# Transformer block: gated linear attention, softmax attention, feed-forward and RMS norms

A Trainium2 kernel in Tile, and a series of changes to it. Each change is traced through the code, then its result is given.

The kernel expresses its work as Python generators whose engine operations Plan emits by estimated clocks, while wait, fire, take and give keys order the streams and count buffers. Weights arrive by DMA as raw tiles and are split into a rounded F32R high part and a low remainder, so projections sum three TensorE products in PSUM; larger products use precomputed block sums. The gated linear attention computes the level products in PSUM, copies or masks each level into attn in SBUF, and multiplies attn with the values. Softmax attention runs six pairs of heads, reading scores from PSUM with VectorE and exponentiating on ScalarE. Tile derives the semaphores from emission order, and rotating tags such as "slot", "big" and the PSUM tags bound the memory.

## The kernel

This version passes the check below. Parts that the changes do not touch are left out, as marked.

~~~python
import math
from contextlib import ExitStack
import numpy as np
import concourse.bass as bass
import concourse.tile as tile
from concourse import mybir
from concourse._compat import with_exitstack
F32 = mybir.dt.float32
F32R = mybir.dt.float32r
I32 = mybir.dt.int32
AF = mybir.ActivationFunctionType
OP = mybir.AluOpType
AX = mybir.AxisListType
S = 512
D = 1024
KT = D // 128
NT = S // 128
NB = S // 128
EPS = 1e-6
BIG = 1e30
LEVELS = (64, 32, 16, 8, 4, 2, 1)
KBS = ((2,), (1, 3), (0,))
KO = (3, 4, 0, 1, 2, 5, 6, 7)
TAU = 1.0 / 16.0
LC, LT, LW, LN, WARM = 1.0, 0.5, 1.0, 0.0, 9
SWITCH = 0.2
BIGS, SLOTS, WPAIRS = 25, 52, 5
NC = 4
O_ORDER = (0, 1, 3, 5, 2, 4, 6)
PRODUCTS = ((0, "X", True, ((0, 0),)), (1, "Y", True, ((0, 0),)), (3, "Z", True, ((1, 1),)), (5, "Z", False, ((0, 1),)),
            (2, "X", False, ((0, 1),)), (4, "X", False, ((1, 1),)), (6, "X", False, ((1, 0),)))
class Op:
    def __init__(self, eng, method, args, kw):
        self.eng, self.method, self.args, self.kw = eng, method, args, kw
        self.out = args[0]
        outs = [args[0]]
        inner = [a for a in list(args[1:]) + [v for k, v in kw.items() if k != "accum_out"] if isinstance(a, bass.AP)]
        if kw.get("accum_out") is not None:
            outs.append(kw["accum_out"])
        if method == "tensor_tensor_reduce":
            outs.append(inner.pop())
        self.outs = [o.tensor.name for o in outs]
        self.ins = [a.tensor.name for a in inner] + (self.outs if "accum_op" in kw else [])
        n = 1
        for c in args[0].shape[1:]:
            n *= c
        self.mode = None
        if eng == "tensor":
            self.mode = inner[-1].shape[0] in (32, 64), args[0].shape[0] in (32, 64)
            wide, long = inner[-1].dtype == F32, max(n, 250) / 2400
            if method != "matmul":
                self.cost = 0.109
            elif wide and inner[-1].shape[0] == 32:
                self.cost = 0.031
            elif wide:
                self.cost = 0.002 + max(n / 600, 0.21) / (1 + (args[0].shape[0] == 64))
            elif inner[-1].shape[0] == 64:
                self.cost = max(n / 2260, 0.12) / 2
            else:
                self.cost = 0.0135 + long
        elif eng == "scalar":
            few = sum(a.shape[-1] == 1 and n > 4 for a in inner) + ("accum_out" in kw)
            self.cost = 0.09 + n / 1200 + 0.093 * few
        elif eng == "vector":
            many = method in ("tensor_scalar", "tensor_copy") and all(a.space == bass.MemoryType.SB for a in inner)
            rate = 0.52 if many else 6.25 if method == "reciprocal" else 1.04
            if method == "tensor_reduce":
                n = 512
            self.cost = 0.075 + n * rate / 1000
        elif eng == "gpsimd":
            self.cost = 0.15 + n * (0.9 if method == "memset" else 2.1) / 1000
        if method == "dma_start":
            self.cost = 0.9 if "accum_op" in kw else 0.06
            self.rate = 170e3 if "accum_op" in kw else 320e3
            self.size = 4 * n * args[0].shape[0]
class Engine:
    def __init__(self, name):
        self.name = name
    def __getattr__(self, method):
        return lambda *args, **kw: Op(self.name, method, args, kw)
class Any:
    def __init__(self, *ops, late=None):
        self.ops = ops
        self.late = late or {}
PE, ACT, DVE, POOL, SP = (Engine(n) for n in ("tensor", "scalar", "vector", "gpsimd", "sync"))
class Plan:
    LAT = 0.12
    def __init__(self, nc, resources):
        self.nc = nc
        self.clock = dict(tensor=0.0, scalar=0.0, vector=0.0, gpsimd=0.0, sync=0.0, dge=0.0, dma=0.0)
        self.ready = {}
        self.done = {}
        self.free = {k: [0.0] * n for k, n in resources.items()}
        self.streams = []
        self.now = 0.0
        self.mode = None
    def spawn(self, gen, prio=0):
        self.streams.append(dict(gen=gen, prio=prio, item=None, at=self.now, sent=None, n=len(self.streams)))
    def fire(self, key, t=None):
        self.done[key] = self.now if t is None else t
    def give(self, res):
        self.free[res].append(self.now)
    def start(self, op, at):
        return max([self.clock[op.eng], at] + [self.ready.get(n, 0.0) for n in op.ins])
    def issue(self, op, at):
        getattr(getattr(self.nc, op.eng), op.method)(*op.args, **op.kw)
        t = self.start(op, at)
        end = t + op.cost
        if op.mode:
            end += SWITCH * (self.mode not in (None, op.mode))
            self.mode = op.mode
        self.clock[op.eng] = end
        if op.method == "dma_start":
            if "accum_op" in op.kw:
                self.clock["dma"] = max(self.clock["dma"], end + 1.0) + op.size / op.rate
                end = self.clock["dma"] + 3.0
            else:
                self.clock["dge"] = max(self.clock["dge"], t) + 0.47
                self.clock["dma"] = max(self.clock["dma"], self.clock["dge"] + 0.65) + op.size / op.rate
                end = self.clock["dma"] + 2.0
        for n in op.outs:
            self.ready[n] = max(self.ready.get(n, 0.0), end + self.LAT)
        return end
    def best(self, st):
        def end(o):
            return self.start(o, st["at"]) + o.cost + st["item"].late.get(o.eng, 0.0)
        return min(st["item"].ops, key=end) if isinstance(st["item"], Any) else st["item"]
    def run(self):
        while self.streams:
            cand, moved = None, False
            for st in list(self.streams):
                while True:
# ... lines 133 to 141 left out
                    if isinstance(it, tuple):
# ... lines 143 to 145 left out
                        elif kind == "delay":
                            st["at"] += key
                        elif kind == "wait":
                            if key not in self.done:
                                break
# ... lines 151 to 165 left out
            if cand is None:
                if moved:
                    continue
                if self.streams:
                    raise RuntimeError("streams wait for ever")
                return
            t, _, _, st, o = cand
            end = 0.0
            for x in o if isinstance(o, list) else [o]:
                end = max(end, self.issue(x, t))
            st["item"], st["sent"] = None, end
@with_exitstack
def hybrid_block_kernel(ctx: ExitStack, tc: tile.TileContext, xT_d, x_d, w0_d, wv_d, wqk_d, wo_d, w1_d, w2_d,
                        nw_d, ba_d, wa2_d, gw_d, fw_d, rb_d, oh_d, cst_d, lm_d, out_d):
    nc = tc.nc
    consts = ctx.enter_context(tc.tile_pool(name="consts", bufs=1))
    wp = ctx.enter_context(tc.tile_pool(name="wp", bufs=BIGS))
    sp = ctx.enter_context(tc.tile_pool(name="sp", bufs=1))
    dr = ctx.enter_context(tc.tile_pool(name="dr", bufs=1, space=bass.MemoryType.DRAM))
    ps = ctx.enter_context(tc.tile_pool(name="ps", bufs=2, space=bass.MemoryType.PSUM))
    ctx.enter_context(tc.manual_schedule())
    BANKS = dict(mm=2, s=2, pt=2, o=1, g=1)
    plan = Plan(nc, dict(BANKS, raw=3, rawv=5, rawo=8, w=WPAIRS, big=BIGS, raw2=3, part=5, lev=4, xp=2))
    spawn, fire, give = plan.spawn, plan.fire, plan.give
    late = dict(copy=LC, tt=LT)
    def slot(name, dt=F32, shape=(128, 512)):
        return sp.tile(list(shape), dt, name=name, tag="slot", bufs=SLOTS)
    def big(name, dt=F32, shape=(128, 1024)):
        return wp.tile(list(shape), dt, name=name, tag="big", bufs=BIGS)
    def small(name, shape):
        return sp.tile(list(shape), F32, name=name, tag="small_" + "_".join(map(str, shape)), bufs=16 if shape[1] <= 2 else 3)
    def bank(tag, name):
        return ps.tile([128, 512], F32, name=name, tag=tag, bufs=BANKS[tag])
    def f32(ap):
        return ap.bitcast(F32)
    def copy(out, src):
        return Any(ACT.activation(out, src, AF.Copy), DVE.tensor_copy(out, src), late=dict(vector=late["copy"]))
    def tt(out, a, b, op, dve=None):
        return Any(DVE.tensor_tensor(out, a, b, op=op), POOL.tensor_tensor(out, a, b, op=op),
                   late=dict(vector=late["tt"] if dve is None else dve))
    nw = consts.tile([128, 2, KT], F32)
    nw2 = consts.tile([128, KT], F32)
    nnw = consts.tile([128, KT], F32)
    hsel = consts.tile([128, 4], F32)
    bav = consts.tile([128, 1], F32)
    ones = consts.tile([128, 128], F32)
    eps = consts.tile([128, 1], F32)
    rstd = consts.tile([128, NT], F32)
    nrstd = consts.tile([128, NT], F32)
# ... lines 215 to 221 left out
    tab = dr.tile([12, 640], F32, name="tab")
# ... lines 223 to 228 left out
    VB = {}
    raws = {}
    def piece(key, src, n=1024):
        pieces.append((key, src, n))
    def fetch():
        for key, src, n in pieces:
# ... lines 235 to 238 left out
            if key[0] == "x3":
                x3[key[1:]] = slot("x3")
                yield SP.dma_start(x3[key[1:]], src)
                continue
            if key == "o":
                yield from fetch_o()
                continue
            if key == "v":
                yield from fetch_v()
                continue
            yield ("take", "raw")
            yield ("take", "big")
            raw = raws[key] = big("wraw")
            yield SP.dma_start(raw[:, :n], src)
            fire(("raw", key))
    def parts(key, src, n=1024):
        yield ("take", "w")
        yield ("take", "big")
        yield ("take", "big")
        hi = big("wh", F32R)
        lo = big("wl", F32R)
        loaded[key] = (hi, lo)
        if key[0] == units[0]:
            for c in (slice(0, 512), slice(512, 1024)):
                yield ACT.activation(hi[:, c], src[:, c], AF.Copy)
            for c in (slice(0, 512), slice(512, 1024)):
                yield DVE.tensor_tensor(lo[:, c], src[:, c], f32(hi[:, c]), op=OP.subtract)
            fire(("w", key))
            return
        if key == ("0", 0):
            for c in (slice(0, 272), slice(272, n)):
                yield DVE.tensor_copy(hi[:, c], src[:, c])
        else:
            yield ACT.activation(hi[:, :n], src[:, :n], AF.Copy)
        fire(("wh", key))
        yield DVE.tensor_tensor(lo[:, :n], src[:, :n], f32(hi[:, :n]), op=OP.subtract)
        fire(("w", key))
    def give_w():
        give("w")
        give("big")
        give("big")
    def cut():
        for key, src, n in pieces:
# ... lines 282 to 285 left out
                yield ("prio", 3)
                continue
            if key == "o":
                yield from cut_o()
                continue
            yield ("wait", ("raw", key))
            yield from parts(key, raws.pop(key), n)
            give("raw")
            give("big")
    def v_plus(n, ip, t, q):
        yield POOL.dma_start(t, wv_d[q[1], 2 * q[0] + ip], accum_op=OP.add)
        VB[n, ip] = t
        fire(("vB", n, ip))
    def fetch_v():
        for n, q, more in ((0, (0, 0), None), (1, (1, 0), None), (3, (0, 0), (0, 1)), (5, (1, 1), None), (4, (0, 1), (1, 1))):
            for ip in range(2):
                yield ("take", "rawv")
                yield ("take", "big")
                VB[n, ip] = t = big("wraw")
                yield SP.dma_start(t, wv_d[q[1], 2 * q[0] + ip])
                if more:
                    spawn(v_plus(n, ip, t, more), 3)
                else:
                    fire(("vB", n, ip))
    def cut_v():
        for n, *_ in PRODUCTS:
            if n == 2:
                yield ("prio", 0.8)
            for ip in range(2):
                yield ("wait", ("vB", n, ip))
                t = VB[n, ip]
                yield from parts(("v", n, ip), t)
# ... lines 318 to 322 left out
    def x_sums():
        def block(t, m):
            return t[:, m * 256:(m + 1) * 256]
        def parts_of(n, src, scaled=True):
            yield ("take", "xp")
            yield ("take", "big")
# ... lines 329 to 339 left out
            fire(("xs", n))
        yield ("wait", ("xl", 7))
        yield ("take", "big")
        s = big("xs")
# ... lines 344 to 361 left out
        give("big")
    def o_plus(n, ip, t, qs):
        for q in qs:
            yield POOL.dma_start(t, wo_d[q[0], q[1], ip], accum_op=OP.add)
        VB["o", n, ip] = t
        fire(("oB", n, ip))
    def fetch_x3():
        for t in range(NT):
            if t % 2 == 0:
                yield ("wait", ("qk", 4 + t // 2))
            for half in range(2):
                x3[t, half] = slot("x3")
                yield SP.dma_start(x3[t, half], x_d[t * 128:(t + 1) * 128, half * 512:half * 512 + 512])
                fire(("x3", t, half))
    def fetch_o():
        for n, q, more in ((0, (0, 0), None), (1, (1, 0), None), (5, (1, 1), None), (4, (0, 1), ((1, 1),))):
            for ip in range(2):
                yield ("take", "rawo")
                yield ("take", "big")
                VB["o", n, ip] = t = big("wraw")
                yield SP.dma_start(t, wo_d[q[0], q[1], ip])
                if more:
                    spawn(o_plus(n, ip, t, more), 3)
                else:
                    fire(("oB", n, ip))
    def cut_o():
        for n in O_ORDER:
            if n == 6:
                yield ("prio", 0.4)
            for ip in range(2):
                yield ("wait", ("oB", n, ip))
                t = VB["o", n, ip]
                yield from parts(("o", n, ip), t)
                if n in (0, 3, 2):
                    m, q = {0: (3, (0, 1)), 3: (2, (1, 1)), 2: (6, (1, 0))}[n]
                    spawn(o_plus(m, ip, t, (q,)), 3)
                else:
                    give("rawo")
                    give("big")
            fire(("o cut", n))
    XS = {}
    units = [(i, c) for c in range(NC) for i in (1, 2)]
    quads = {}
    B = {}
    def quad_d(u, q, ip):
        return (w1_d if u[0] == 1 else w2_d)[u[1], q[0], q[1], ip]
# ... lines 408 to 422 left out
    def give_raw():
        give("big")
        give("raw2")
    def sums_ff(u, ip):
        def plus(t, q):
            yield POOL.dma_start(t, quad_d(u, q, ip), accum_op=OP.add)
        def add(a, b):
            yield DVE.tensor_tensor(a, a, b, op=OP.add)
        def made(n, t):
            B[u, n, ip] = t
            fire(("B", u, n, ip))
        def done(n):
            yield ("wait", ("cut", u, n, ip))
        def loaded_(n):
            yield ("wait", ("quad", u, n, ip))
            return quads[u, n, ip]
# ... lines 439 to 487 left out
    def give_after(u, n, ip):
        def stream():
            yield ("wait", ("cut", u, n, ip))
            give_raw()
        spawn(stream(), 0)
    def fewer():
        for _ in range(2):
            yield ("take", "w")
    def cut_ff():
        for u in units:
            for o, (n, *_) in enumerate(PRODUCTS):
# ... lines 499 to 507 left out
                for ip in range(2):
                    yield ("wait", ("B", u, n, ip))
                    yield from parts((u, n, ip), B[u, n, ip])
                    fire(("cut", u, n, ip))
                    if n in (1, 4, 6):
                        give_raw()
    def scaled_x(k):
        yield ("wait", ("x", k))
        for c in (slice(0, 256), slice(256, 512)) if k == 0 else (slice(0, 512),):
            yield ACT.activation(xh[k][:, c], xT[k][:, c], AF.Copy, scale=nw[:, 0, k:k + 1])
        fire(("xh", k))
        if k == 0:
            yield ("wait", ("wh", ("0", 0)))
        yield DVE.scalar_tensor_tensor(xl[k], xT[k], nw[:, 0, k:k + 1], f32(xh[k]), op0=OP.mult, op1=OP.subtract)
        fire(("xl", k))
        sq = ssx if k == 0 else slot("sq")
        if k:
            yield ("wait", ("ssx", k - 1))
        yield ACT.activation(sq, xT[k], AF.Square)
        if k:
            yield DVE.tensor_tensor(ssx, ssx, sq, op=OP.add)
        fire(("ssx", k))
    def newton(y, m, t):
        yield DVE.tensor_tensor(t, y, y, op=OP.mult)
        yield DVE.scalar_tensor_tensor(t, t, -0.5, m, op0=OP.mult, op1=OP.mult)
        yield DVE.scalar_tensor_tensor(y, t, 1.5, y, op0=OP.add, op1=OP.mult)
    def rsqrt(y, m, t):
        yield ACT.activation(y, m, AF.Ln)
        yield ACT.activation(y, y, AF.Exp, scale=-0.5)
        yield from newton(y, m, t)
    def load_small():
        yield ("wait", ("xh", 1))
        for t, d in ((cst, cst_d[:, 0:512]), (smask, cst_d[:, 512:1024]), (hsel, cst_d[:, 1024:1028]), (rb[:34, :12], rb_d),
                     (bav, ba_d), (wa2[:16], wa2_d)):
            yield POOL.dma_start(t, d)
        for i in range(2):
            yield POOL.dma_start(oneh[i][:34], oh_d[:, i * 320:(i + 1) * 320])
        fire("consts")
        spawn(bias_table(oneh), 1)
        yield POOL.dma_start(lmask, lm_d)
        yield POOL.dma_start(gw, bass.AP(tensor=gw_d.tensor, offset=gw_d.offset, ap=[[0, 128], [1, 256]]))
    def row_scale():
        yield ("wait", "first6")
        yield ("wait", ("ssx", KT - 1))
        yield ("take", "mm")
        yield ("take", "mm")
        rsp = bank("mm", "rsp")
        yield [PE.matmul(rsp[:, 2 * t:2 * t + 2], ssx[:, t * 128:(t + 1) * 128], ones[:, :2], start=True, stop=True)
               for t in range(NT)]
# ... lines 557 to 577 left out
    def bias_table(oneh):
        yield ("wait", "R")
        for i in range(2):
            yield ("take", "s")
            vt = bank("s", "vt")
            yield PE.matmul(vt[:, :320], rb, oneh[i], start=True, stop=True)
            vals = slot("vals", shape=(12, 320))
            yield DVE.tensor_copy(vals, vt[:12, :320])
            give("s")
            yield POOL.dma_start(tab[:, i * 320:(i + 1) * 320], vals)
        fire("tab")
# ... lines 589 to 591 left out
    G = {}
    gated = [0, 0]
    mf, mh, ml = [None] * 4, [None] * 4, [None] * 4
    MS = {}
    def mix_out(k, src, res):
        i = KO.index(k)
        m = i % 4
        lo_, hi_ = src[:, :256], src[:, 256:]
        def parts_of(n, s):
            hi, lo = (x[m] for x in MS[n])
            yield ACT.activation(hi, s, AF.Copy)
            yield DVE.tensor_tensor(lo, s, f32(hi), op=OP.subtract)
            fire(("m", n, m))
        def blocks(n):
            if n in (2, 3):
                MS[n] = []
                for _ in range(2):
                    yield ("take", "big")
                    t = big("ms", F32R)
                    MS[n].append([t[:, j * 256:(j + 1) * 256] for j in range(4)])
            elif n not in MS:
                MS[n] = [[t[:, j] for t in [slot("ms", F32R, (128, 2, 256)) for _ in range(2)] for j in range(2)] for _ in range(2)]
        if i < 4:
            mf[m] = slot("mf")
            yield ACT.activation(mf[m], src, AF.Copy)
            give(res)
            fire(("mf", m))
            yield from blocks(0)
            yield from parts_of(0, mf[m][:, :256])
            yield ("prio", 2)
            yield ("wait", "late mix")
            yield from blocks(4)
            s = slot("md")[:, :256]
            yield DVE.tensor_tensor(s, mf[m][:, :256], mf[m][:, 256:], op=OP.subtract)
            yield from parts_of(4, s)
            return
        mh[m] = slot("mh", F32R)
        ml[m] = slot("ml", F32R)
        yield ACT.activation(mh[m], src, AF.Copy)
        fire(("m", 1, m))
        yield DVE.tensor_tensor(ml[m], src, f32(mh[m]), op=OP.subtract)
        fire(("m", 6, m))
        yield ("wait", ("mf", m))
        if m == 0:
            for n in (3, 2):
                yield from blocks(n)
            fire("late mix")
        else:
            yield ("wait", "late mix")
        yield from blocks(5)
        if m < 3:
            yield ("prio", 2)
        t = slot("md", shape=(128, 2, 256))
        s, f = t[:, 0], t[:, 1]
        yield DVE.tensor_tensor(s, mf[m][:, 256:], hi_, op=OP.subtract)
        yield from parts_of(3, s)
        yield DVE.tensor_tensor(s, s, mf[m][:, :256], op=OP.subtract)
        yield DVE.tensor_tensor(f, s, lo_, op=OP.add)
        give(res)
        yield from parts_of(5, f)
        yield from parts_of(2, s)
# ... lines 653 to 657 left out
    def first():
        for k in range(KT):
            yield ("wait", ("xh", k))
            yield ("wait", ("wh", ("0", k)))
            wh, wl = loaded.pop(("0", k))
            for i, (xx, ww) in enumerate(((xh[k], wh), (xl[k], wh), (xh[k], wl))):
                if i:
                    yield ("wait", (("xl", k), ("w", ("0", k)))[i - 1])
                kw = dict(start=(k == 0 and i == 0), stop=(k == KT - 1 and i == 2))
                yield ([PE.matmul(acc_v[t][:, :272], xx[:, t * 128:(t + 1) * 128], ww[:, :272], **kw) for t in range(NT)]
# ... lines 668 to 672 left out
    def gla():
# ... lines 674 to 712 left out
        for h in range(4):
            yield POOL.memset(attn[h], 0.0)
        for l0 in range(0, len(LEVELS), 2):
            pair = list(enumerate(LEVELS))[l0:l0 + 2]
            for li, _ in pair:
                yield ("wait", ("lev", li))
            lp = []
            for r in ("s", "s", "pt", "pt"):
                yield ("take", r)
                lp.append(bank(r, "lp"))
            ops = []
            for i, (li, L) in enumerate(pair):
                kq = lev.pop(li)
                for n in range(NB):
                    for h in range(4):
                        c = kq[32 * h:32 * h + 32, n * 128:(n + 1) * 128]
                        o = lp[h][:, i * 256 + n * 64:i * 256 + (n + 1) * 64]
                        ops.append(PE.matmul(o.rearrange("p (m l) -> p m l", l=L), c,
                                             c.rearrange("p (m l) -> p m l", l=2 * L)[:, :, L:], start=True, stop=True))
            yield ops
            for i, (li, L) in enumerate(pair):
                give("lev")
                m = 64 // L
                mk = lmask[:, li, :].rearrange("p (m l) -> p m l", l=L)[:, None, :, :].to_broadcast([128, NB, m, L])
                for h, r in enumerate(("s", "s", "pt", "pt")):
                    o4 = attn[h].rearrange("p n (m l) -> p n m l", l=2 * L)[:, :, :, L:]
                    src = lp[h][:, i * 256:i * 256 + 256].rearrange("p (n m l) -> p n m l", n=NB, l=L)
                    if L >= 32:
                        for j in range(m):
                            rows = slice(2 * L * j, 2 * L * j + L)
                            yield ACT.activation(o4[rows, :, j], src[rows, :, j], AF.Copy)
                    else:
                        yield DVE.copy_predicated(o4, mk, src)
                    if li == pair[-1][0]:
                        give(r)
        fire("attn")
        yield ("wait", "carry")
        eq, dv, smk = st["gla"]
        oB = [slot(f"oB{i}", shape=(128, 2, 256)) for i in range(2)]
        ops, op_ = [], []
        for i in range(2):
            yield ("take", "pt")
            op_.append(bank("pt", "op"))
        for n in range(1, NB):
            ops.append(PE.matmul(op_[n // 2][:, n % 2 * 256:n % 2 * 256 + 256], eq[:, n * 128:(n + 1) * 128], smk[n - 1],
                                 start=n < 3, stop=False, skip_group_check=True))
        for n in range(NB):
            for h in range(4):
                for c in (0, 64):
                    ops.append(PE.matmul(op_[n // 2][c:c + 64, n % 2 * 256 + h * 64:n % 2 * 256 + (h + 1) * 64],
                                         attn[h][:, n, c:c + 64], vB[n // 2][:, n % 2, h * 64:(h + 1) * 64],
                                         start=False, stop=h == 3, skip_group_check=True))
        yield ops
        for i in range(2):
            yield DVE.tensor_tensor(oB[i].rearrange("p t c -> p (t c)"), op_[i], dv[i].rearrange("p t c -> p (t c)"), op=OP.add)
            give("pt")
        yield ("wait", "G")
        for i in range(2):
# ... lines 771 to 773 left out
            yield ACT.activation(sq, of, AF.Square)
            m8, y8, t8 = (small(x, (128, 8)) for x in ("m8", "y8", "t8"))
            yield DVE.tensor_reduce(m8, sq.rearrange("p (g v) -> p g v", v=64), axis=AX.X, op=OP.add)
            yield DVE.tensor_scalar(m8, m8, 1.0 / 64.0, EPS, op0=OP.mult, op1=OP.add)
            yield from rsqrt(y8, m8, t8)
            yield DVE.tensor_tensor(ov, ov, y8[:, :, None].to_broadcast([128, 8, 64]), op=OP.mult)
            yield DVE.tensor_tensor(oB[i], oB[i], G[i], op=OP.mult)
        for f in range(2):
# ... lines 782 to 850 left out
    def attention():
        yield ("wait", "tab")
        yield ("wait", "attn")
        for p in range(6):
            nb = []
            for e in range(2):
                nb.append(slot("nb"))
                yield SP.dma_start(nb[e], bass.AP(tensor=tab.tensor, offset=tab.offset + (2 * p + e) * 640, ap=[[1, 128], [1, 512]]))
            yield ("wait", ("qk", p))
            (qh, ql), (kh, kl) = st[p]
            P = []
            for e in range(2):
                A0, A1, A2 = slot("P0"), slot("P1"), slot("P2", shape=(128, 256))
                P.append([A1[:, 384:512], A2[:, 0:256], A1[:, 0:384], A0[:, 0:512]])
            for qbs in ((3, ), (2, 0, 1)) if p in (1, 2, 3, 4) else ((3,), (2, 0), (1,)):
                apart = len(qbs) > 1 and 1 in qbs
                sps, sps1 = [], []
                for e in range(2):
                    yield ("take", "s")
                    sps.append(bank("s", "sps"))
                    if apart:
                        yield ("take", "og"[e])
                        sps1.append(bank("og"[e], "sps"))
                ops, at, n0 = [], {}, 0
                for qb in qbs:
                    n = 128 * (qb + 1)
                    qs = slice(qb * 128, (qb + 1) * 128)
                    for e in range(2):
                        at[qb, e] = sps1[e][:, :n] if apart and qb == 1 else sps[e][:, n0:n0 + n]
                    for j, (qq, kk) in enumerate(((qh, kh), (ql, kh), (qh, kl))):
                        for e in range(2):
                            rows = slice(64 * e, 64 * e + 64)
                            ops.append(PE.matmul(at[qb, e], qq[rows, qs], kk[rows, :n], start=(j == 0), stop=(j == 2),
                                                 skip_group_check=True))
                    if not (apart and qb == 1):
                        n0 += n
                yield ops
                last = [x for x in qbs if not (apart and x == 1)][-1]
                for qb in qbs:
                    for e in range(2):
                        free = "og"[e] if apart and qb == 1 else "s" if qb == last else None
                        spawn(softmax(P[e][qb], at[qb, e], nb[e][:, 384 - 128 * qb:512], (p, e, qb), free), 1)
            give("big")
            give("big")
            if p == 5:
                give("w")
                fire("scores")
            for kbs in KBS:
# ... lines 899 to 901 left out
    def turn(P, kbs, key):
        for qb in range(min(kbs), NB):
            yield ("wait", (*key, qb))
        yield ("take", "pt")
        pt = bank("pt", "ptp")
        n = 0
        off = {}
# ... lines 909 to 920 left out
    def values():
        for ps_ in ((0, 1), (2, 3), (4,), (5,)):
# ... lines 923 to 932 left out
            for p, po in zip(ps_, pos):
                for kbs in KBS:
                    th = [st.pop(("th", p, e, kbs))[0] for e in range(2)]
                    n = 0
                    for kb in kbs:
                        w_ = slice(n, n + 512 - 128 * kb)
                        n = w_.stop
                        for e in range(2):
                            rows = slice(64 * e, 64 * e + 64)
                            v = vS[p // 3, kb][:, p % 3 * 128 + 64 * e:p % 3 * 128 + 64 * e + 64]
                            ops.append(PE.matmul(po[rows, 128 * kb:], v, th[e][:, w_], start=(kb == 2), stop=(kb == 0),
                                                 skip_group_check=True))
            yield ops
            for p, po, r in zip(ps_, pos, "og"):
                spawn(mix_out(p if p < 3 else p + 2, po, r), 1)
    def softmax(P, s, nb, key, last):
        mn, z, rz = (small(x, (128, 1)) for x in ("mn", "z", "rz"))
        yield DVE.tensor_tensor_reduce(P, s, nb, 1.0, 3e38, OP.add, OP.min, mn)
        if last:
            give(last)
        yield ACT.activation(P, P, AF.Exp, bias=mn, scale=-1.0, accum_out=z)
        yield DVE.reciprocal(rz, z)
        yield Any(DVE.tensor_scalar(P, P, rz, None, op0=OP.mult), ACT.activation(P, P, AF.Copy, scale=rz),
                  late=dict(vector=LN))
        fire(key)
    def turned(pt, n, off, kbs, key):
        th = slot("th")
        yield Any(ACT.activation(th[:, :n], pt[:, :n], AF.Copy), DVE.tensor_copy(th[:, :n], pt[:, :n]),
                  late=dict(vector=late["copy"]))
        give("pt")
        st["th", *key, kbs] = (th, off)
        fire(("th", *key, kbs))
    def dense(acc, w, ah, al, first, last, ks=range(8), cols=slice(0, 512), k0=0):
        wh, wl = w
        ks = list(ks)
        for i, k in enumerate(ks):
            w_ = slice((k0 + i) * 128, (k0 + i + 1) * 128)
            yield [PE.matmul(acc, ww[:, w_], xx[:, cols], start=(first and i + j == 0),
                             stop=(last and i == len(ks) - 1 and j == 2))
                   for j, (ww, xx) in enumerate(((wh, ah[k]), (wh, al[k]), (wl, ah[k])))]
# ... lines 973 to 1055 left out
    def k_out(p, acc):
        tk = slot("tk")
        yield DVE.tensor_tensor(tk, acc, R, op=OP.mult)
        give("mm")
        yield ("take", "big")
        k2 = big("k2", F32R, (128, 2, 512))
        yield copy(k2[:, 0], tk)
        yield DVE.tensor_tensor(k2[:, 1], tk, f32(k2[:, 0]), op=OP.subtract)
        yield ("wait", ("q", p))
        st[p].append((k2[:, 0], k2[:, 1]))
        fire(("qk", p))
    def qk_proj(p):
        for i, out in enumerate((q_out, k_out)):
            yield ("wait", ("w", ("qk", p, i)))
            yield ("take", "mm")
            acc = bank("mm", "qkps")
            yield from dense(acc, loaded.pop(("qk", p, i)), xh, xl, True, True)
            give_w()
            spawn(out(p, acc), 0.5)
# ... lines 1075 to 1089 left out
    def new(name, dt=F32):
        return slot(name, dt, (128, 2, 256))
    ssq = {}
    def square_sum(t, half, cols=slice(0, 512), more=False):
        q = small("ssq", (128, 1))
        second = t in ssq
# ... lines 1096 to 1107 left out
        else:
            yield DVE.tensor_scalar(ssq[t], q, 1.0 / D, EPS, op0=OP.mult, op1=OP.add)
            fire(("ssq0", t))
    def inv_rms(t, last=False):
        yield ("wait", ("ssq", t))
        plan.done.pop(("ssq", t))
# ... lines 1114 to 1123 left out
    def x2_done(t, half):
        second = t in ssq
        yield from square_sum(t, half)
        if second:
            yield from inv_rms(t)
            y = st.pop(("inv", t))
            for hf in range(2):
                spawn(y_out(t, hf, y), 0.3)
# ... lines 1132 to 1142 left out
    def y_out(t, half, y):
# ... lines 1144 to 1168 left out
        fire(("yf", t, half))
    def split(hi, lo, src):
        yield ACT.activation(hi, src, AF.Copy)
        yield DVE.tensor_tensor(lo, src, f32(hi), op=OP.subtract)
    def subtract(a, b, c):
        yield DVE.tensor_tensor(a, b, c, op=OP.subtract)
    def y_parts():
# ... lines 1176 to 1273 left out
    A = {}
    FIRST = dict(X=("s", "s"), Y=("pt", "pt"), Z=("mm", "mm"))
    TAGS = {1: dict(X=("mm", "mm"), Y=("pt", "pt"), Z=("s", "s")), 2: dict(X=("o", "g"), Y=("pt", "pt"), Z=("s", "s"))}
# ... lines 1277 to 1308 left out
    def a_parts(c):
        def quad(j, tok):
            out = []
            for ip in range(2):
                yield ("wait", ("h", c, j, tok, ip))
                out.append(hq.pop((c, j, tok, ip)))
            return out
        def parts_of(n, src):
            for ip in range(2):
                yield ("take", "part")
                hi, lo = new("Ah", F32R), new("Al", F32R)
                yield from split(hi, lo, src[ip])
                A[c, n, ip] = (hi, lo)
                fire(("A", c, n, ip))
        def urgent(o):
            if c == NC - 1:
                yield ("prio", 1.4 + o)
# ... lines 1326 to 1349 left out
        yield from parts_of(6, a22)
    def last_add(q, acc, cols, end):
        t = 2 + q
        yield DVE.tensor_tensor(x3[t, 0][:, cols], x3[t, 0][:, cols], acc[:, cols], op=OP.add)
        if end is None:
            fire("begun")
            return
        spawn(square_sum(t, 0, cols, not end), -1)
        if end:
            spawn(final(t, 0), -1)
            fire("last x")
# ... lines 1361 to 1376 left out
    def weighted(t, half):
        yield ("wait", "fw")
        if t < 2:
            fire(("xw", t))
            return
        yield ("wait", ("w", ((2, NC - 1), 6, 1)))
        st["xw", t] = xw = slot("xw")
        yield POOL.tensor_tensor(xw, x3[t, half], fw[:, half * 512:half * 512 + 512], op=OP.mult)
        fire(("xw", t))
# ... lines 1386 to 1408 left out
    def load_fw():
        nonlocal fw
        yield ("wait", ("cut", (2, NC - 1), 1, 1))
        yield ("take", "big")
        fw = big("fw")
        yield SP.dma_start(fw, bass.AP(tensor=fw_d.tensor, offset=fw_d.offset, ap=[[0, 128], [1, 1024]]))
        yield ACT.activation(fw, fw, AF.Copy, scale=-0.5)
        fire("fw")
# ... lines 1417 to 1484 left out
    def main():
        yield from first()
        for p in range(2):
            yield from qk_proj(p)
        yield from v_proj()
        for p in range(2, 6):
            yield from qk_proj(p)
        yield from out_proj()
        yield from ffn()
    for k in range(KT):
        piece(("0", k), w0_d[k], 528)
        if k < KT - 1:
            piece(("x", k + 1), xT_d[k + 1])
    for p in range(2):
        for i in range(2):
            piece(("qk", p, i), wqk_d[2 * p + i])
    piece("v", None)
    for p in range(2, 6):
        for i in range(2):
            piece(("qk", p, i), wqk_d[2 * p + i])
    piece("o", None)
    def start():
        yield ACT.dma_start(nw, nw_d)
        yield SP.dma_start(xT[0], xT_d[0])
        fire(("x", 0))
        nc.scalar.preload_act_table_set("natural_log_exp_and_others")
        plan.clock["scalar"] += 1.3
        yield DVE.memset(ones, 1.0)
        yield DVE.memset(eps, EPS)
        for z in (rb, wa2, *oneh, alT):
            yield POOL.memset(z, 0.0)
        yield DVE.tensor_scalar(nw2, nw[:, 1], -0.5, None, op0=OP.mult)
        yield DVE.tensor_scalar(nnw, nw[:, 0], -1.0, None, op0=OP.mult)
        yield ("take", "mm")
        warm = bank("mm", "warm")
        for _ in range(WARM):
            yield PE.matmul(warm[:, :128], ones, ones, start=True, stop=True)
        give("mm")
    spawn(start(), 0)
# ... lines 1524 to 1537 left out
def _bucket(n):
    n = np.maximum(n, 0)
    logv = np.log(np.maximum(n, 1).astype(np.float32) / 16).astype(np.float32) / np.float32(math.log(2048 / 16))
    large = np.minimum(16 + (logv * np.float32(16)).astype(np.int32), 31)
    return np.where(n < 16, n, large)
def _constants():
# ... lines 1544 to 1554 left out
    cst[:, 128:256] = np.eye(128)[::-1]
    p = np.arange(128)
    cst[:, 256:512] = p[:, None] // 32 == np.arange(256)[None, :] // 64
    cst[:, 512:1024] = np.arange(512)[None, :] % 128 != 0
    cst[p, 1024 + p // 32] = 1.0
    lm = np.zeros((128, len(LEVELS), 64), np.int32)
    for li, L in enumerate(LEVELS):
        i = np.array([x for x in range(128) if x // L % 2 == 1])
        j = np.arange(128)
        lm[:, li, :] = (j[:, None] // L % 2 == 0) & (j[:, None] // (2 * L) == i[None, :] // (2 * L))
    return oh, ind, cst, lm
def kernel(x, norm1_w, w_in, gla_w_a2, gla_b_a, gla_norm_w, w_out, norm2_w, w_ff1, w_ff2, rel_bias, final_norm_w):
    import concourse.bacc as _bacc
    from concourse.bass_utils import run_bass_kernel_spmd as _run
# ... lines 1569 to 1573 left out
    aq, ak, av, bq, bk, bv, br, ba, cq, ck, cv = np.split(
        wi, [384, 768, 1152, 1280, 1408, 1664, 1920, 1936, 2320, 2704], axis=1)
    def kt(w):
        return w.reshape(w.shape[0] // 128, 128, w.shape[1])
    w0 = kt(np.concatenate([bv, ba, bq, bk], axis=1))
    wv = np.stack([kt(np.concatenate([v, br[:, i * 128:(i + 1) * 128]], axis=1)).reshape(4, 2, 128, 512)
                   .transpose(0, 2, 1, 3).reshape(4, 128, 1024) for i, v in enumerate((av, cv))])
    def cols(w):
        m = w.shape[1] // 128
        return w.reshape(-1, 128, m, 128).transpose(2, 1, 0, 3)
    q_ = np.concatenate([cols(aq), cols(cq)])
    k_ = np.concatenate([cols(ak), cols(ck)])
    wqk = np.stack([q_, k_], axis=1).reshape(12, 128, 1024)
    wo = w_out[0].reshape(8, 128, 1024)[list(KO)].reshape(2, 2, 2, 128, 2, 512).transpose(0, 4, 1, 3, 2, 5).reshape(2, 2, 2, 128, 1024)
    w1 = w_ff1[0].reshape(2, 2, 2, 128, NC, 2, 512).transpose(4, 0, 5, 1, 3, 2, 6).reshape(NC, 2, 2, 2, 128, 1024)
    w2 = w_ff2[0].reshape(NC, 2, 2, 2, 128, 2, 512).transpose(0, 1, 5, 2, 4, 3, 6).reshape(NC, 2, 2, 2, 128, 1024)
    nw = np.stack([n.reshape(8, 128).T for n in (norm1_w, norm2_w)], axis=1)
    ins = dict(xT=x[0].T.reshape(8, 128, 512), x=x[0], w0=w0, wv=wv, wqk=wqk, wo=wo, w1=w1, w2=w2, nw=nw,
               ba=gla_b_a.reshape(128, 1), wa2=gla_w_a2[0], gw=gla_norm_w.reshape(1, 256), fw=final_norm_w.reshape(1, 1024),
               rb=np.concatenate([rel_bias, ind]), oh=oh, cst=cst, lm=lm)
    nc = _bacc.Bacc("TRN2", target_bir_lowering=False, num_devices=1)
    arrays, args = {}, []
    for name, arr in ins.items():
        arr = np.ascontiguousarray(arr)
        arrays[f"in_{name}"] = arr
        args.append(nc.dram_tensor(f"in_{name}", arr.shape, mybir.dt.from_np(arr.dtype), kind="ExternalInput").ap())
    args.append(nc.dram_tensor("out_0", (512, 1024), F32, kind="ExternalOutput").ap())
    with tile.TileContext(nc) as tc:
        hybrid_block_kernel(tc, *args)
    r = _run(nc, [arrays], core_ids=[0])
    return np.ascontiguousarray(r.results[0]["out_0"]).reshape(1, 512, 1024)
~~~

## The check

Each version is built for the chip and then run in the instruction-level simulator with its race detector on. The run must end, and the outputs must be finite and agree with the reference within bounds. A version can fail by a data race (a PSUM bank conflict among them), a semaphore race, a deadlock, NaN or inf, wrong values, a read of memory that it has not written, or a refusal by the build. The simulator fills memory that was never written with NaN and refuses most reads of bytes that still belong to an earlier tile. Tile gives a tile its slot at its first write; tiles of one tag take their slots in the order in which the code first writes them, while other ready work may be reordered; a deadlock over slots is found when the kernel is built.

## Change 1, to the kernel above

This one passes the check and is taken as given; some later changes start from it.

~~~diff
--- before.py
+++ after.py
@@ -53,7 +53,7 @@
             elif wide and inner[-1].shape[0] == 32:
                 self.cost = 0.031
             elif wide:
-                self.cost = 0.002 + max(n / 600, 0.21) / (1 + (args[0].shape[0] == 64))
+                self.cost = 0.002 + max(n / 600 / (1 + (args[0].shape[0] == 64)), 0.21)
             elif inner[-1].shape[0] == 64:
                 self.cost = max(n / 2260, 0.12) / 2
             else:
~~~

## Change 2, to the kernel above

~~~diff
--- before.py
+++ after.py
@@ -51,9 +51,9 @@
             if method != "matmul":
                 self.cost = 0.109
             elif wide and inner[-1].shape[0] == 32:
-                self.cost = 0.031
+                self.cost = 0.024
             elif wide:
-                self.cost = 0.002 + max(n / 600, 0.21) / (1 + (args[0].shape[0] == 64))
+                self.cost = 0.002 + max(n / 600, 0.21 if args[0].shape[0] > 64 else 0.132) / {32: 4, 64: 2}.get(args[0].shape[0], 1) + 0.2 * (n == 512 and args[0].shape[0] == 128)
             elif inner[-1].shape[0] == 64:
                 self.cost = max(n / 2260, 0.12) / 2
             else:
@@ -724,25 +724,42 @@
             for i, (li, L) in enumerate(pair):
                 kq = lev.pop(li)
                 for n in range(NB):
-                    for h in range(4):
-                        c = kq[32 * h:32 * h + 32, n * 128:(n + 1) * 128]
-                        o = lp[h][:, i * 256 + n * 64:i * 256 + (n + 1) * 64]
-                        ops.append(PE.matmul(o.rearrange("p (m l) -> p m l", l=L), c,
-                                             c.rearrange("p (m l) -> p m l", l=2 * L)[:, :, L:], start=True, stop=True))
+                    for rows in (slice(0, 64), slice(64, 128)):
+                        for h in range(4):
+                            c = kq[32 * h:32 * h + 32, n * 128:(n + 1) * 128]
+                            o = lp[h][rows, i * 256 + n * 64:i * 256 + (n + 1) * 64]
+                            if L == 32:
+                                o = o.rearrange("p (m l) -> p m l", l=L)
+                                d = c.rearrange("p (m l) -> p m l", l=2 * L)[:, :, L:]
+                            elif L == 64:
+                                o = o.rearrange("p (l k) -> p l k", k=2)
+                                d = c[:, L:].rearrange("p (k l) -> p l k", k=2)
+                            else:
+                                o = o.rearrange("p (m l k) -> p m l k", l=L, k=4)
+                                d = c.rearrange("p (k m l) -> p m l k", k=4, l=2 * L)[:, :, L:]
+                            ops.append(PE.matmul(o, c[:, rows], d, start=True, stop=True))
             yield ops
             for i, (li, L) in enumerate(pair):
                 give("lev")
-                m = 64 // L
-                mk = lmask[:, li, :].rearrange("p (m l) -> p m l", l=L)[:, None, :, :].to_broadcast([128, NB, m, L])
+                m = 16 // L
+                mk = lmask[:, li, :].rearrange("p (m l) -> p m l", l=64 if L > 16 else 4 * L)
                 for h, r in enumerate(("s", "s", "pt", "pt")):
-                    o4 = attn[h].rearrange("p n (m l) -> p n m l", l=2 * L)[:, :, :, L:]
-                    src = lp[h][:, i * 256:i * 256 + 256].rearrange("p (n m l) -> p n m l", n=NB, l=L)
-                    if L >= 32:
-                        for j in range(m):
-                            rows = slice(2 * L * j, 2 * L * j + L)
-                            yield ACT.activation(o4[rows, :, j], src[rows, :, j], AF.Copy)
+                    src = lp[h][:, i * 256:i * 256 + 256].rearrange("p (n c) -> p n c", n=NB)
+                    o4 = attn[h].rearrange("p n (l k) -> p n l k", k=4)
+                    if L == 64:
+                        yield ACT.activation(o4[:64, :, :, 2:], src[:64].rearrange("p n (l k) -> p n l k", k=2), AF.Copy)
+                    elif L == 32:
+                        for j in range(2):
+                            rows = slice(64 * j, 64 * j + 32)
+                            yield ACT.activation(o4[rows, :, :, 2 * j + 1], src[rows, :, 32 * j:32 * j + 32], AF.Copy)
+                    elif L >= 16:
+                        for j in range(4):
+                            rows = slice(32 * j, 32 * j + 16)
+                            yield ACT.activation(o4[rows, :, 16:, j], src[rows].rearrange("p n (l k) -> p n l k", k=4)[:, :, :, j], AF.Copy)
                     else:
-                        yield DVE.copy_predicated(o4, mk, src)
+                        o4 = attn[h].rearrange("p n (m l) -> p n m l", l=8 * L)[:, :, :, 4 * L:]
+                        yield DVE.copy_predicated(o4, mk[:, None, :, :].to_broadcast([128, NB, m, 4 * L]),
+                                                  src.rearrange("p n (m l) -> p n m l", l=4 * L))
                     if li == pair[-1][0]:
                         give(r)
         fire("attn")
@@ -758,9 +775,9 @@
                                  start=n < 3, stop=False, skip_group_check=True))
         for n in range(NB):
             for h in range(4):
-                for c in (0, 64):
-                    ops.append(PE.matmul(op_[n // 2][c:c + 64, n % 2 * 256 + h * 64:n % 2 * 256 + (h + 1) * 64],
-                                         attn[h][:, n, c:c + 64], vB[n // 2][:, n % 2, h * 64:(h + 1) * 64],
+                for k in range(4):
+                    ops.append(PE.matmul(op_[n // 2][32 * k:32 * k + 32, n % 2 * 256 + h * 64:n % 2 * 256 + (h + 1) * 64],
+                                         attn[h][:, n, k::4], vB[n // 2][:, n % 2, h * 64:(h + 1) * 64],
                                          start=False, stop=h == 3, skip_group_check=True))
         yield ops
         for i in range(2):
@@ -946,12 +963,24 @@
             for p, po, r in zip(ps_, pos, "og"):
                 spawn(mix_out(p if p < 3 else p + 2, po, r), 1)
     def softmax(P, s, nb, key, last):
-        mn, z, rz = (small(x, (128, 1)) for x in ("mn", "z", "rz"))
+        mn = small("mn", (128, 1))
+        p, side, qb = key
+        if ("z", p, qb) not in st:
+            st["z", p, qb] = small("z", (128, 2)), small("rz", (128, 2))
+        z, rz = st["z", p, qb]
         yield DVE.tensor_tensor_reduce(P, s, nb, 1.0, 3e38, OP.add, OP.min, mn)
         if last:
             give(last)
-        yield ACT.activation(P, P, AF.Exp, bias=mn, scale=-1.0, accum_out=z)
-        yield DVE.reciprocal(rz, z)
+        yield ACT.activation(P, P, AF.Exp, bias=mn, scale=-1.0, accum_out=z[:, side:side + 1])
+        fire(("z", *key))
+        yield ("wait", ("z", p, 1 - side, qb))
+        if ("z", p, qb) in st:
+            st.pop(("z", p, qb))
+            yield DVE.reciprocal(rz, z)
+            fire(("rz", p, qb))
+        else:
+            yield ("wait", ("rz", p, qb))
+        rz = rz[:, side:side + 1]
         yield Any(DVE.tensor_scalar(P, P, rz, None, op0=OP.mult), ACT.activation(P, P, AF.Copy, scale=rz),
                   late=dict(vector=LN))
         fire(key)
@@ -1559,7 +1588,7 @@
     cst[p, 1024 + p // 32] = 1.0
     lm = np.zeros((128, len(LEVELS), 64), np.int32)
     for li, L in enumerate(LEVELS):
-        i = np.array([x for x in range(128) if x // L % 2 == 1])
+        i = np.array([x for x in np.arange(128).reshape(4, 32).T.flat if x // L % 2 == 1])
         j = np.arange(128)
         lm[:, li, :] = (j[:, None] // L % 2 == 0) & (j[:, None] // (2 * L) == i[None, :] // (2 * L))
     return oh, ind, cst, lm
~~~

The change interleaves the query columns of attn by four, computes the level products in 64-row halves, retunes costs, and shares one reciprocal between softmax sides. Two things are to be checked: whether the writes into attn, the column order of lmask and the k::4 reads follow one permutation, and whether both columns of z are written before the reciprocal and rz before either side reads it.

For L <= 16, `d = c.rearrange("p (k m l) -> p m l k", k=4, l=2 * L)[:, :, L:]` puts query 32k + 2Lm + L + l in `lp` column 4Lm + 4l + k. The copy's target starts at 8Lm + 4L, so that query lands in `attn` column 4(2Lm + L + l) + k. L == 32 sends query 64j + 32 + l to column 4l + 2j + 1; L == 64 sends 64 + 32k + l to 4l + 2 + k.

`np.arange(128).reshape(4, 32).T.flat` lists 32k + l at position 4l + k, so the kept mask columns run 4Lm + 4l + k, matching `src`. `attn[h][:, n, k::4]` selects queries 32k to 32k + 31 for `op_` partitions from 32k. All three follow one permutation.

Each side writes `z[:, side:side + 1]`, fires `("z", *key)`, then waits for the other side's key. Both hold the same tiles before `st.pop`. The first to resume emits `reciprocal(rz, z)` after both exponentials and fires `("rz", p, qb)`; the other waits for that key. Tile turns this emission order into semaphores, and `give(last)` precedes the waits, so no bank is held.

Verdict: it passes the check.

Result: the version passed the check.

## Change 3, to the kernel above

~~~diff
--- before.py
+++ after.py
@@ -22,7 +22,7 @@
 KBS = ((2,), (1, 3), (0,))
 KO = (3, 4, 0, 1, 2, 5, 6, 7)
 TAU = 1.0 / 16.0
-LC, LT, LW, LN, WARM = 1.0, 0.5, 1.0, 0.0, 9
+LC, LT, LW, LN, WARM = 1.0, 0.5, 1.0, 0.0, 6
 SWITCH = 0.2
 BIGS, SLOTS, WPAIRS = 25, 52, 5
 NC = 4
@@ -175,8 +175,8 @@
                 end = max(end, self.issue(x, t))
             st["item"], st["sent"] = None, end
 @with_exitstack
-def hybrid_block_kernel(ctx: ExitStack, tc: tile.TileContext, xT_d, x_d, w0_d, wv_d, wqk_d, wo_d, w1_d, w2_d,
-                        nw_d, ba_d, wa2_d, gw_d, fw_d, rb_d, oh_d, cst_d, lm_d, out_d):
+def hybrid_block_kernel(ctx: ExitStack, tc: tile.TileContext, xT_d, x_d, w0n_d, w0_d, wv_d, wqk_d, wo_d, w1_d, w2_d,
+                        ba_d, wa2_d, gw_d, fw_d, rb_d, oh_d, cst_d, lm_d, out_d):
     nc = tc.nc
     consts = ctx.enter_context(tc.tile_pool(name="consts", bufs=1))
     wp = ctx.enter_context(tc.tile_pool(name="wp", bufs=BIGS))
@@ -289,7 +289,14 @@
                 yield from cut_o()
                 continue
             yield ("wait", ("raw", key))
-            yield from parts(key, raws.pop(key), n)
+            raw = raws.pop(key)
+            if key == ("0", 0):
+                yield DVE.tensor_copy(nw, raw[:, 272:288].rearrange("p (c k) -> p c k", c=2))
+                fire("nw")
+            yield from parts(key, raw, n)
+            if key == ("0", 0):
+                yield DVE.tensor_scalar(nw2, nw[:, 1], -0.5, None, op0=OP.mult)
+                yield DVE.tensor_scalar(nnw, nw[:, 0], -1.0, None, op0=OP.mult)
             give("raw")
             give("big")
     def v_plus(n, ip, t, q):
@@ -513,12 +520,14 @@
                         give_raw()
     def scaled_x(k):
         yield ("wait", ("x", k))
+        yield ("wait", "nw")
         for c in (slice(0, 256), slice(256, 512)) if k == 0 else (slice(0, 512),):
             yield ACT.activation(xh[k][:, c], xT[k][:, c], AF.Copy, scale=nw[:, 0, k:k + 1])
         fire(("xh", k))
         if k == 0:
             yield ("wait", ("wh", ("0", 0)))
-        yield DVE.scalar_tensor_tensor(xl[k], xT[k], nw[:, 0, k:k + 1], f32(xh[k]), op0=OP.mult, op1=OP.subtract)
+        for c in (slice(0, 256), slice(256, 512)) if k == 0 else (slice(0, 512),):
+            yield DVE.scalar_tensor_tensor(xl[k][:, c], xT[k][:, c], nw[:, 0, k:k + 1], f32(xh[k][:, c]), op0=OP.mult, op1=OP.subtract)
         fire(("xl", k))
         sq = ssx if k == 0 else slot("sq")
         if k:
@@ -536,7 +545,8 @@
         yield ACT.activation(y, y, AF.Exp, scale=-0.5)
         yield from newton(y, m, t)
     def load_small():
-        yield ("wait", ("xh", 1))
+        yield ("wait", ("xh", 2))
+        yield POOL.tensor_copy(misc[:1, 255:256], xh[2][:1, :1].bitcast(F32))
         for t, d in ((cst, cst_d[:, 0:512]), (smask, cst_d[:, 512:1024]), (hsel, cst_d[:, 1024:1028]), (rb[:34, :12], rb_d),
                      (bav, ba_d), (wa2[:16], wa2_d)):
             yield POOL.dma_start(t, d)
@@ -737,7 +747,7 @@
                 for h, r in enumerate(("s", "s", "pt", "pt")):
                     o4 = attn[h].rearrange("p n (m l) -> p n m l", l=2 * L)[:, :, :, L:]
                     src = lp[h][:, i * 256:i * 256 + 256].rearrange("p (n m l) -> p n m l", n=NB, l=L)
-                    if L >= 32:
+                    if L >= 16:
                         for j in range(m):
                             rows = slice(2 * L * j, 2 * L * j + L)
                             yield ACT.activation(o4[rows, :, j], src[rows, :, j], AF.Copy)
@@ -946,12 +956,24 @@
             for p, po, r in zip(ps_, pos, "og"):
                 spawn(mix_out(p if p < 3 else p + 2, po, r), 1)
     def softmax(P, s, nb, key, last):
-        mn, z, rz = (small(x, (128, 1)) for x in ("mn", "z", "rz"))
+        mn = small("mn", (128, 1))
+        p, side, qb = key
+        if ("z", p, qb) not in st:
+            st["z", p, qb] = small("z", (128, 2)), small("rz", (128, 2))
+        z, rz = st["z", p, qb]
         yield DVE.tensor_tensor_reduce(P, s, nb, 1.0, 3e38, OP.add, OP.min, mn)
         if last:
             give(last)
-        yield ACT.activation(P, P, AF.Exp, bias=mn, scale=-1.0, accum_out=z)
-        yield DVE.reciprocal(rz, z)
+        yield ACT.activation(P, P, AF.Exp, bias=mn, scale=-1.0, accum_out=z[:, side:side + 1])
+        fire(("z", *key))
+        yield ("wait", ("z", p, 1 - side, qb))
+        if ("z", p, qb) in st:
+            st.pop(("z", p, qb))
+            yield DVE.reciprocal(rz, z)
+            fire(("rz", p, qb))
+        else:
+            yield ("wait", ("rz", p, qb))
+        rz = rz[:, side:side + 1]
         yield Any(DVE.tensor_scalar(P, P, rz, None, op0=OP.mult), ACT.activation(P, P, AF.Copy, scale=rz),
                   late=dict(vector=LN))
         fire(key)
@@ -1504,8 +1526,9 @@
             piece(("qk", p, i), wqk_d[2 * p + i])
     piece("o", None)
     def start():
-        yield ACT.dma_start(nw, nw_d)
-        yield SP.dma_start(xT[0], xT_d[0])
+        plan.clock["dge"] = -0.6
+        for i in range(2):
+            yield SP.dma_start(xT[0][:, i * 256:i * 256 + 256], xT_d[0][:, i * 256:i * 256 + 256])
         fire(("x", 0))
         nc.scalar.preload_act_table_set("natural_log_exp_and_others")
         plan.clock["scalar"] += 1.3
@@ -1513,8 +1536,6 @@
         yield DVE.memset(eps, EPS)
         for z in (rb, wa2, *oneh, alT):
             yield POOL.memset(z, 0.0)
-        yield DVE.tensor_scalar(nw2, nw[:, 1], -0.5, None, op0=OP.mult)
-        yield DVE.tensor_scalar(nnw, nw[:, 0], -1.0, None, op0=OP.mult)
         yield ("take", "mm")
         warm = bank("mm", "warm")
         for _ in range(WARM):
@@ -1588,7 +1609,7 @@
     w1 = w_ff1[0].reshape(2, 2, 2, 128, NC, 2, 512).transpose(4, 0, 5, 1, 3, 2, 6).reshape(NC, 2, 2, 2, 128, 1024)
     w2 = w_ff2[0].reshape(NC, 2, 2, 2, 128, 2, 512).transpose(0, 1, 5, 2, 4, 3, 6).reshape(NC, 2, 2, 2, 128, 1024)
     nw = np.stack([n.reshape(8, 128).T for n in (norm1_w, norm2_w)], axis=1)
-    ins = dict(xT=x[0].T.reshape(8, 128, 512), x=x[0], w0=w0, wv=wv, wqk=wqk, wo=wo, w1=w1, w2=w2, nw=nw,
+    ins = dict(xT=x[0].T.reshape(8, 128, 512), x=x[0], w0n=np.concatenate([w0[0][:, :272], nw.reshape(128, 16)], axis=1), w0=w0, wv=wv, wqk=wqk, wo=wo, w1=w1, w2=w2,
                ba=gla_b_a.reshape(128, 1), wa2=gla_w_a2[0], gw=gla_norm_w.reshape(1, 256), fw=final_norm_w.reshape(1, 1024),
                rb=np.concatenate([rel_bias, ind]), oh=oh, cst=cst, lm=lm)
     nc = _bacc.Bacc("TRN2", target_bir_lowering=False, num_devices=1)
~~~

The change drops the separate nw load, fills nw from the first w0 piece, splits early x work, moves level 16 to ScalarE, and pairs softmax reciprocals. Two things are to be checked: whether raw[:, 272:288] for key ("0", 0) holds the norm weights when nw is copied from it, and whether both columns of z are written before the shared reciprocal fills rz.

`piece(("0", k), w0_d[k], 528)` makes the source for key ("0", 0) `w0_d[0]`, and `yield SP.dma_start(raw[:, :n], src)` fills columns 0 to 527 from it. `w0` concatenates bv (256), ba (16), bq (128) and bk (128), so columns 272 to 287 are the first 16 columns of bq. The norm weights sit only in the new input `w0n`. Its parameter `w0n_d` is introduced by this diff, so no unchanged line can name it, and the only added lines that name the input are the signature and `ins`. The old load from `nw_d` is deleted.

`DVE.tensor_copy(nw, ...)` therefore fills `nw` with query weights. `scaled_x` multiplies every `xT[k]` by `nw[:, 0, k:k + 1]` to form `xh` and `xl`, and `nw2` and `nnw` are derived from the same tile. `ssx` squares unscaled `xT`, so nothing cancels the error.

In `softmax` each side fires after writing its own column of `z` and waits for the other's key before the reciprocal, so that place holds. The orders are kept, but the projections consume a wrongly scaled input.

Verdict: it gives wrong values.

Result: the version gave wrong values.

~~~text
output 0 (1, 512, 1024): relative error 1.409e+00 (under 2e-2 is asked for); farthest at (0, 485, 123): 25.909942626953125 for -30.0028018951416
~~~

## Change 4, on top of change 1

~~~diff
--- before.py
+++ after.py
@@ -753,15 +753,13 @@
         for i in range(2):
             yield ("take", "pt")
             op_.append(bank("pt", "op"))
-        for n in range(1, NB):
-            ops.append(PE.matmul(op_[n // 2][:, n % 2 * 256:n % 2 * 256 + 256], eq[:, n * 128:(n + 1) * 128], smk[n - 1],
-                                 start=n < 3, stop=False, skip_group_check=True))
         for n in range(NB):
-            for h in range(4):
-                for c in (0, 64):
-                    ops.append(PE.matmul(op_[n // 2][c:c + 64, n % 2 * 256 + h * 64:n % 2 * 256 + (h + 1) * 64],
-                                         attn[h][:, n, c:c + 64], vB[n // 2][:, n % 2, h * 64:(h + 1) * 64],
-                                         start=False, stop=h == 3, skip_group_check=True))
+            o = op_[n // 2][:, n % 2 * 256:n % 2 * 256 + 256]
+            vb = vB[n // 2][:, n % 2, :]
+            if n:
+                ops.append(PE.matmul(o, eq[:, n * 128:(n + 1) * 128], smk[n - 1], start=True, stop=False, skip_group_check=True))
+            ops.extend(PE.matmul(o[:, h * 64:(h + 1) * 64], attn[h][:, n, :], vb[:, h * 64:(h + 1) * 64],
+                                 start=(n == 0 and h == 0), stop=h == 3, skip_group_check=True) for h in range(4))
         yield ops
         for i in range(2):
             yield DVE.tensor_tensor(oB[i].rearrange("p t c -> p (t c)"), op_[i], dv[i].rearrange("p t c -> p (t c)"), op=OP.add)
@@ -862,33 +860,40 @@
             for e in range(2):
                 A0, A1, A2 = slot("P0"), slot("P1"), slot("P2", shape=(128, 256))
                 P.append([A1[:, 384:512], A2[:, 0:256], A1[:, 0:384], A0[:, 0:512]])
-            for qbs in ((3, ), (2, 0, 1)) if p in (1, 2, 3, 4) else ((3,), (2, 0), (1,)):
-                apart = len(qbs) > 1 and 1 in qbs
-                sps, sps1 = [], []
+            for qbs in ((3,), (2, 0), (1,)) if p not in (1, 2, 3, 4) else ((3,), (2, 0, 1)):
+                sps = []
                 for e in range(2):
                     yield ("take", "s")
                     sps.append(bank("s", "sps"))
-                    if apart:
-                        yield ("take", "og"[e])
-                        sps1.append(bank("og"[e], "sps"))
+                more = None
+                if 1 in qbs:
+                    more = sps[0]
+                    if len(qbs) > 1:
+                        yield ("take", "g")
+                        more = bank("g", "sps")
+                    else:
+                        give("s")
                 ops, at, n0 = [], {}, 0
                 for qb in qbs:
                     n = 128 * (qb + 1)
                     qs = slice(qb * 128, (qb + 1) * 128)
                     for e in range(2):
-                        at[qb, e] = sps1[e][:, :n] if apart and qb == 1 else sps[e][:, n0:n0 + n]
+                        at[qb, e] = more[:, e * 256:e * 256 + 256] if qb == 1 else sps[e][:, n0:n0 + n]
                     for j, (qq, kk) in enumerate(((qh, kh), (ql, kh), (qh, kl))):
                         for e in range(2):
                             rows = slice(64 * e, 64 * e + 64)
                             ops.append(PE.matmul(at[qb, e], qq[rows, qs], kk[rows, :n], start=(j == 0), stop=(j == 2),
                                                  skip_group_check=True))
-                    if not (apart and qb == 1):
-                        n0 += n
+                    n0 += n
                 yield ops
-                last = [x for x in qbs if not (apart and x == 1)][-1]
+                left = [2]
                 for qb in qbs:
                     for e in range(2):
-                        free = "og"[e] if apart and qb == 1 else "s" if qb == last else None
+                        free = None
+                        if qb == 1:
+                            free = ("g" if len(qbs) > 1 else "s", left)
+                        elif qb in (0, 3):
+                            free = ("s", [1])
                         spawn(softmax(P[e][qb], at[qb, e], nb[e][:, 384 - 128 * qb:512], (p, e, qb), free), 1)
             give("big")
             give("big")
@@ -949,7 +954,9 @@
         mn, z, rz = (small(x, (128, 1)) for x in ("mn", "z", "rz"))
         yield DVE.tensor_tensor_reduce(P, s, nb, 1.0, 3e38, OP.add, OP.min, mn)
         if last:
-            give(last)
+            last[1][0] -= 1
+            if not last[1][0]:
+                give(last[0])
         yield ACT.activation(P, P, AF.Exp, bias=mn, scale=-1.0, accum_out=z)
         yield DVE.reciprocal(rz, z)
         yield Any(DVE.tensor_scalar(P, P, rz, None, op0=OP.mult), ACT.activation(P, P, AF.Copy, scale=rz),
~~~

The change issues the op_ products per block over all 128 rows, and puts both sides' qb == 1 scores into one bank, more, released through a shared counter. Two things are to be checked: whether the "s" and "g" gives match their takes and follow the last read, and whether each side's three-matmul sum in more survives the other side's start=True.

Group `(3,)` takes two "s" banks and has two `("s", [1])` gives. In `(2, 0)` the two qb == 0 softmaxes give both. In `(1,)` the unused second bank is given at once, and `left = [2]` releases `more` only after the second `tensor_tensor_reduce`. With `(2, 0, 1)` one "g" take meets one "g" give. These counts match.

For p == 0, group `(1,)` sets `more = sps[0]`, and both sides write it: e == 0 columns 0 to 255, e == 1 columns 256 to 511, each over 128 partitions. Their operands come from `rows = slice(64 * e, 64 * e + 64)`, hence row tiles at partitions 0 and 64. They stand next to each other in `ops`, with no wait between. The Trainium skill's PSUM page says different row tiles may not write one bank × quadrant together, and that software must order them. The pair collides, on a chip too.

A second fault lies in the sums: the e == 1 `start=True` clears the whole bank's bits, so e == 0's j == 1 product would overwrite its j == 0 product. The collision comes first, between the two j == 0 matmuls.

Verdict: it fails with a data race.

Result: the version failed with a data race.

~~~text
PsumBankConflict: PSUM bank conflict (core 0): PE WRITE(sps_1275) and the earlier PE WRITE(sps_1275) both use PSUM bank 0, partitions 0-31, and nothing orders them: the earlier instruction is PE instruction #565 and engine PE is only synchronized with PE instructions through #555. PSUM collision: two Tensor Engine matmuls from different row tiles (stationary operands at SBUF partitions 0 and 64, tiling mode 64x128) write the same PSUM bank quadrant (partitions 0-127 and 0-127) without ordering. The PE array runs different row tiles of one tiling mode concurrently; on trn2 this is NRT error 1004 (PSUM_COLLISION) at 4 or more fp32 columns per matmul and silently wrong sums at 1-2 columns. Order the two with a semaphore wait, or put them on different banks. (neuron-cc's scheduler fences such pairs, in a pass concourse does not run; Tile serializes the accesses to each PSUM bank.)
[cut]
~~~

## Change 5, on top of change 1

~~~diff
--- before.py
+++ after.py
@@ -23,7 +23,6 @@
 KO = (3, 4, 0, 1, 2, 5, 6, 7)
 TAU = 1.0 / 16.0
 LC, LT, LW, LN, WARM = 1.0, 0.5, 1.0, 0.0, 9
-SWITCH = 0.2
 BIGS, SLOTS, WPAIRS = 25, 52, 5
 NC = 4
 O_ORDER = (0, 1, 3, 5, 2, 4, 6)
@@ -44,9 +43,7 @@
         n = 1
         for c in args[0].shape[1:]:
             n *= c
-        self.mode = None
         if eng == "tensor":
-            self.mode = inner[-1].shape[0] in (32, 64), args[0].shape[0] in (32, 64)
             wide, long = inner[-1].dtype == F32, max(n, 250) / 2400
             if method != "matmul":
                 self.cost = 0.109
@@ -93,7 +90,6 @@
         self.free = {k: [0.0] * n for k, n in resources.items()}
         self.streams = []
         self.now = 0.0
-        self.mode = None
     def spawn(self, gen, prio=0):
         self.streams.append(dict(gen=gen, prio=prio, item=None, at=self.now, sent=None, n=len(self.streams)))
     def fire(self, key, t=None):
@@ -105,11 +101,7 @@
     def issue(self, op, at):
         getattr(getattr(self.nc, op.eng), op.method)(*op.args, **op.kw)
         t = self.start(op, at)
-        end = t + op.cost
-        if op.mode:
-            end += SWITCH * (self.mode not in (None, op.mode))
-            self.mode = op.mode
-        self.clock[op.eng] = end
+        self.clock[op.eng] = end = t + op.cost
         if op.method == "dma_start":
             if "accum_op" in op.kw:
                 self.clock["dma"] = max(self.clock["dma"], end + 1.0) + op.size / op.rate
@@ -724,11 +716,12 @@
             for i, (li, L) in enumerate(pair):
                 kq = lev.pop(li)
                 for n in range(NB):
-                    for h in range(4):
-                        c = kq[32 * h:32 * h + 32, n * 128:(n + 1) * 128]
-                        o = lp[h][:, i * 256 + n * 64:i * 256 + (n + 1) * 64]
-                        ops.append(PE.matmul(o.rearrange("p (m l) -> p m l", l=L), c,
-                                             c.rearrange("p (m l) -> p m l", l=2 * L)[:, :, L:], start=True, stop=True))
+                    for rows in (slice(0, 64), slice(64, 128)):
+                        for h in range(4):
+                            c = kq[32 * h:32 * h + 32, n * 128:(n + 1) * 128]
+                            o = lp[h][rows, i * 256 + n * 64:i * 256 + (n + 1) * 64]
+                            ops.append(PE.matmul(o.rearrange("p (m l) -> p m l", l=L), c[:, rows],
+                                                 c.rearrange("p (m l) -> p m l", l=2 * L)[:, :, L:], start=True, stop=True))
             yield ops
             for i, (li, L) in enumerate(pair):
                 give("lev")
@@ -753,15 +746,13 @@
         for i in range(2):
             yield ("take", "pt")
             op_.append(bank("pt", "op"))
-        for n in range(1, NB):
-            ops.append(PE.matmul(op_[n // 2][:, n % 2 * 256:n % 2 * 256 + 256], eq[:, n * 128:(n + 1) * 128], smk[n - 1],
-                                 start=n < 3, stop=False, skip_group_check=True))
         for n in range(NB):
-            for h in range(4):
-                for c in (0, 64):
-                    ops.append(PE.matmul(op_[n // 2][c:c + 64, n % 2 * 256 + h * 64:n % 2 * 256 + (h + 1) * 64],
-                                         attn[h][:, n, c:c + 64], vB[n // 2][:, n % 2, h * 64:(h + 1) * 64],
-                                         start=False, stop=h == 3, skip_group_check=True))
+            o = op_[n // 2][:, n % 2 * 256:n % 2 * 256 + 256]
+            vb = vB[n // 2][:, n % 2, :]
+            if n:
+                ops.append(PE.matmul(o, eq[:, n * 128:(n + 1) * 128], smk[n - 1], start=True, stop=False, skip_group_check=True))
+            ops.extend(PE.matmul(o[:, h * 64:(h + 1) * 64], attn[h][:, n, :], vb[:, h * 64:(h + 1) * 64],
+                                 start=(n == 0 and h == 0), stop=h == 3, skip_group_check=True) for h in range(4))
         yield ops
         for i in range(2):
             yield DVE.tensor_tensor(oB[i].rearrange("p t c -> p (t c)"), op_[i], dv[i].rearrange("p t c -> p (t c)"), op=OP.add)
@@ -862,34 +853,26 @@
             for e in range(2):
                 A0, A1, A2 = slot("P0"), slot("P1"), slot("P2", shape=(128, 256))
                 P.append([A1[:, 384:512], A2[:, 0:256], A1[:, 0:384], A0[:, 0:512]])
-            for qbs in ((3, ), (2, 0, 1)) if p in (1, 2, 3, 4) else ((3,), (2, 0), (1,)):
-                apart = len(qbs) > 1 and 1 in qbs
-                sps, sps1 = [], []
+            for qbs in ((3,), (2, 0), (1,)):
+                sps = []
                 for e in range(2):
                     yield ("take", "s")
                     sps.append(bank("s", "sps"))
-                    if apart:
-                        yield ("take", "og"[e])
-                        sps1.append(bank("og"[e], "sps"))
                 ops, at, n0 = [], {}, 0
                 for qb in qbs:
                     n = 128 * (qb + 1)
                     qs = slice(qb * 128, (qb + 1) * 128)
-                    for e in range(2):
-                        at[qb, e] = sps1[e][:, :n] if apart and qb == 1 else sps[e][:, n0:n0 + n]
+                    at[qb] = slice(n0, n0 + n)
                     for j, (qq, kk) in enumerate(((qh, kh), (ql, kh), (qh, kl))):
                         for e in range(2):
                             rows = slice(64 * e, 64 * e + 64)
-                            ops.append(PE.matmul(at[qb, e], qq[rows, qs], kk[rows, :n], start=(j == 0), stop=(j == 2),
+                            ops.append(PE.matmul(sps[e][:, at[qb]], qq[rows, qs], kk[rows, :n], start=(j == 0), stop=(j == 2),
                                                  skip_group_check=True))
-                    if not (apart and qb == 1):
-                        n0 += n
+                    n0 += n
                 yield ops
-                last = [x for x in qbs if not (apart and x == 1)][-1]
                 for qb in qbs:
                     for e in range(2):
-                        free = "og"[e] if apart and qb == 1 else "s" if qb == last else None
-                        spawn(softmax(P[e][qb], at[qb, e], nb[e][:, 384 - 128 * qb:512], (p, e, qb), free), 1)
+                        spawn(softmax(P[e][qb], sps[e][:, at[qb]], nb[e][:, 384 - 128 * qb:512], (p, e, qb), qb == qbs[-1]), 1)
             give("big")
             give("big")
             if p == 5:
@@ -949,7 +932,7 @@
         mn, z, rz = (small(x, (128, 1)) for x in ("mn", "z", "rz"))
         yield DVE.tensor_tensor_reduce(P, s, nb, 1.0, 3e38, OP.add, OP.min, mn)
         if last:
-            give(last)
+            give("s")
         yield ACT.activation(P, P, AF.Exp, bias=mn, scale=-1.0, accum_out=z)
         yield DVE.reciprocal(rz, z)
         yield Any(DVE.tensor_scalar(P, P, rz, None, op0=OP.mult), ACT.activation(P, P, AF.Copy, scale=rz),
~~~

The change removes the mode-switch cost, splits the level products into 64-row halves, issues the op_ products per block, and runs every pair's scores through two "s" banks. Two things are to be checked: whether each start=True into op_ leaves every sum still accumulating in that bank intact, and whether each "s" bank stays unreused until softmax has read all its score blocks.

`op_[0]` first gets n == 0: h == 0 has `start=True` and clears the bank's bits, so h == 1 to 3 overwrite columns 64 to 255. Each of these sums is a single product. Then n == 1 starts with `eq` times `smk[0]` on columns 256 to 511. The Trainium skill's PSUM page says a start clears bits, not data, so the finished columns 0 to 255 stay; the four `attn` products then add where the bits are set. `op_[1]` runs likewise: n == 3 starts after n == 2's last h, and matmuls complete in program order. No open sum meets a start.

Each p takes 3 × 2 "s" banks; the softmaxes for qb 3, 0 and 1 give 3 × 2 back, each after its `tensor_tensor_reduce`, the only read of the scores. In `(2, 0)` the widths 384 + 128 fill 512 columns, qb == 2's sum ends before qb == 0's start, and its softmax is spawned first at equal priority. Tile gives a later `sps` the bank only once every reader of the earlier tile has finished. Side e writes only `sps[e]`, so the two row tiles use separate banks.

Verdict: it passes the check.

Result: the version passed the check.
